# A change to a kernel

A Trainium2 kernel in raw Bass for eight cores. Each change is traced through the code before it is run; then its result is given, and at the end why.

## The inputs

From the reference program:

~~~python
D_MODEL = 1024
BATCH = 8
SEQ = 2048
DEPTH = 2
DEC_BATCH = 32
DEC_SEQ = 32
PAST_LEN = 1024
CHUNK = 64
LEFT_CHUNKS = 8
BAND = (LEFT_CHUNKS + 1) * CHUNK
Q_BLOCK = 128
HEAD_DIM = 64
A_HEADS = D_MODEL // (2 * HEAD_DIM)
B_HEADS = D_MODEL // HEAD_DIM
D_FF = 4 * D_MODEL
REL_CLIP = 128
ROPE_THETA = 10000.0
EPS = 1e-6
NEG_INF = -1e30
N_A = DEPTH // 2
N_B = DEPTH - N_A
def setup_inputs(seed: int = 0) -> dict:
    key = jax.random.key(seed)
    ks = jax.random.split(key, 20)
    f32 = jnp.float32
    lb = min(LEFT_CHUNKS * CHUNK, PAST_LEN)
    def nrm(k, shape, scale):
        return jax.random.normal(k, shape, f32) * scale
    return {
        "x_prompt": nrm(ks[0], (BATCH, SEQ, D_MODEL), 1.0),
        "x_sample": nrm(ks[1], (DEC_BATCH, DEC_SEQ, D_MODEL), 1.0),
        "cache_a_k": nrm(ks[2], (N_A, DEC_BATCH, PAST_LEN, A_HEADS, 2 * HEAD_DIM), 1.0),
        "cache_a_v": nrm(ks[3], (N_A, DEC_BATCH, PAST_LEN, A_HEADS, 2 * HEAD_DIM), 1.0),
        "cache_b_k": nrm(ks[4], (DEC_BATCH, lb, B_HEADS, HEAD_DIM), 1.0),
        "cache_b_v": nrm(ks[5], (DEC_BATCH, lb, B_HEADS, HEAD_DIM), 1.0),
        "g_attn": 1.0 + nrm(ks[6], (DEPTH, D_MODEL), 0.02),
        "w_a_qkv": nrm(ks[7], (N_A, D_MODEL, 3 * D_MODEL), D_MODEL ** -0.5),
        "a_lambda": nrm(ks[8], (N_A, 4, HEAD_DIM), 0.1),
        "a_subln": 1.0 + nrm(ks[9], (N_A, 2 * HEAD_DIM), 0.02),
        "w_a_o": nrm(ks[10], (N_A, D_MODEL, D_MODEL), D_MODEL ** -0.5),
        "g_kv": 1.0 + nrm(ks[11], (D_MODEL,), 0.02),
        "w_kv": nrm(ks[12], (D_MODEL, 2 * D_MODEL), D_MODEL ** -0.5),
        "w_b_q": nrm(ks[13], (N_B, D_MODEL, D_MODEL), D_MODEL ** -0.5),
        "b_rel": nrm(ks[14], (N_B, B_HEADS, 2 * REL_CLIP + 1), 0.5),
        "w_b_o": nrm(ks[15], (N_B, D_MODEL, D_MODEL), D_MODEL ** -0.5),
        "g_mlp": 1.0 + nrm(ks[16], (DEPTH, D_MODEL), 0.02),
        "w_ff1": nrm(ks[17], (DEPTH, D_MODEL, D_FF), D_MODEL ** -0.5),
        "w_ff2": nrm(ks[18], (DEPTH, D_FF, D_MODEL), 0.5 * D_FF ** -0.5),
        "g_final": 1.0 + nrm(ks[19], (D_MODEL,), 0.02),
    }
~~~

## The kernel

This version passes the check below. Parts that the changes do not touch are left out, as marked.

~~~python
import math
from collections import defaultdict
from contextlib import ExitStack
import numpy as np
import concourse.bass as bass
import concourse.mybir as mybir
from concourse.bass_utils import run_bass_kernel_spmd
F32 = mybir.dt.float32
BF16 = mybir.dt.bfloat16
AF = mybir.ActivationFunctionType
ALU = mybir.AluOpType
AX = mybir.AxisListType
D = 1024
SEQ = 2048
NT = 17
NTOK = NT * 128
PAST = 1024
DFF = 4096
EPS = 1e-6
# ... lines 20 to 23 left out
LAM0 = 0.8 - 0.6 * math.exp(-0.3 * 0)
# ... lines 25 to 29 left out
    def __init__(self, sem, step=1):
        self.sem = sem
        self.step = step
        self.total = 0
        self.base = 0
    def up(self):
        self.total += self.step
        return self.sem, self.step
    def at(self, k):
        return self.base + k * self.step
    def next_phase(self):
        self.base = self.total
def prompt_steps(layer):
    steps = []
    for j in range(4):
# ... lines 45 to 51 left out
        for n, kb in enumerate(kbs):
# ... lines 53 to 61 left out
def plan_a0():
# ... lines 63 to 69 left out
    ns, total = len(steps), 8 * 136
    count = 8 * ns
    last = {}
    for g in range(count):
        last[9 * (g // ns) + steps[g % ns]["j"]] = g
    need = {}
# ... lines 76 to 101 stand in the diff
                tau += 1
            elif mm < mark[g]:
                mm += 1
                if mm in ends:
                    pairs[g].append(ends.index(mm))
            else:
                break
    done, turns, turn_of = defaultdict(list), defaultdict(list), {}
    for f, g in last.items():
# ... lines 111 to 117 stand in the diff
(A0_STEPS, A0_NS, A0_G, A0_LAST, A0_MARK, A0_TURN_MARK, A0_TURN_STEP, A0_PAIRS, A0_TURN_AT, A0_DONE, A0_TURNS, A0_TURN_OF) = plan_a0()
A0_NTURN = len(A0_TURN_MARK)
def build_nc():
    nc = bass.Bass("TRN2", target_bir_lowering=False)
    def din(name, shape):
        return nc.dram_tensor(name, list(shape), F32, kind="ExternalInput").ap()
# ... lines 124 to 157 left out
    with ExitStack() as es:
        sigs = []
        def sig(name, step=1):
            s = Sig(es.enter_context(nc.semaphore(name)), step)
            sigs.append(s)
            return s
# ... lines 164 to 166 left out
        def sbuf(stack, name, shape, dt):
            uniq[0] += 1
            return stack.enter_context(nc.sbuf_tensor("%s_%d" % (name, uniq[0]), list(shape), dt))
        def psum(name, shape, dt):
            return es.enter_context(nc.psum_tensor(name, list(shape), dt))
# ... lines 172 to 183 left out
        neglam = sbuf(es, "neglam", [128, 1], F32)
        gsubr = sbuf(es, "gsubr", [128, 128], F32)
        PS_S = [psum("pss0", [128, 2, 512], F32), psum("pss1", [128, 2, 512], F32)]
        PS_O = psum("pso", [128, 4, 512], F32)
# ... lines 188 to 191 left out
        def obank(k):
            return PS_O[:, k, :]
        cs_in, pat_in, lamb_in, gsub_in = dsig("cs_in"), dsig("pat_in"), dsig("lamb_in"), dsig("gsub_in")
        x_in = [dsig("x_in%d" % t) for t in range(NT)]
        ss_clear, sq_done, var_done, root_done, rstd_done = sig("ss_clear"), sig("sq_done"), sig("var_done"), sig("root_done"), sig("rstd_done")
        grow_in, xn_done, xt_done, a_done = dsig("grow_in"), sig("xn_done"), sig("xt_done"), sig("a_done")
        w_in = [dsig("w_in%d" % i) for i in range(4)]
        lam_step, lam_exp = sig("lam_step"), sig("lam_exp")
        q_done, qprod_done, qlow_done, qhigh_done, qt_done, b_done = sig("q_done"), sig("qprod_done"), sig("qlow_done"), sig("qhigh_done"), sig("qt_done"), sig("b_done")
        wkv_in = [dsig("wkv_in0"), dsig("wkv_in1")]
        kv_done, kprod_done, krot_done = sig("kv_done"), sig("kprod_done"), sig("krot_done")
        kst_done, vst_done, k16_done, v_done = sig("kst_done"), sig("vst_done"), sig("k16_done"), sig("v_done")
        ktr_done, kt_done = sig("ktr_done"), sig("kt_done")
        turn_done, turned = sig("turn_done"), sig("turned")
        kout = [dsig("kout%d" % i) for i in range(4)]
# ... lines 207 to 213 stand in the diff
        ckt_done, ckc_done, sqk_done, ssb_done, sexp_done, spv_done = (
            sig("ckt_done"), sig("ckc_done"), sig("sqk_done"), sig("ssb_done"), sig("sexp_done"), sig("spv_done"))
        proj_done, h_done = sig("proj_done"), sig("h_done")
        w1_in = [dsig("w1_in0"), dsig("w1_in1")]
        w2_in = [dsig("w2_in0"), dsig("w2_in1")]
        up_done, relu_done, h1_done, down_done = sig("up_done"), sig("relu_done"), sig("h1_done"), sig("down_done")
        ext_in, ext_done, rep_out = dsig("ext_in"), sig("ext_done"), dsig("rep_out")
        ys_done = sig("ys_done")
# ... lines 222 to 225 left out
        def act_squares(e, t, junk):
            e.activation(out=junk[:], in_=h[:, t, :], func=AF.Square, accum_out=ss[:, t:t + 1]).then_inc(*sq_done.up())
        def dve_clear_ss(e):
            e.memset(ss[:], 0.0).then_inc(*ss_clear.up())
        def dve_rstd(e):
            e.wait_ge(sq_done.sem, sq_done.at(NT))
            e.tensor_scalar(rstd[:], ss[:], 1.0 / D, EPS, ALU.mult, ALU.add).then_inc(*var_done.up())
            e.wait_ge(root_done.sem, root_done.at(1))
            e.reciprocal(rstd[:], rstd[:]).then_inc(*rstd_done.up())
# ... lines 235 to 237 left out
        def dve_norm_rows(e, xn, grow, k0):
            for t in range(NT):
# ... lines 240 to 242 left out
                e.scalar_tensor_tensor(xn[k % 2][:], h[:, t, :], rstd[:, t:t + 1], grow[:], ALU.mult, ALU.mult).then_inc(*xn_done.up())
# ... lines 244 to 253 left out
        def act_norm_rows(e, k0):
            for t in range(NT):
                k = k0 + t
                e.wait_ge(xt_done.sem, xt_done.at(k + 1))
                e.activation(out=A[:, :, t * 128:(t + 1) * 128], in_=sbank16(k % 2, 0).rearrange("p (k c) -> p k c", k=8),
                             func=AF.Copy).then_inc(*a_done.up())
# ... lines 260 to 263 left out
        def phase_q0(B, grow, xn, junk, Wq, tcq, tsq, qr, lamb, lamt):
            r4 = "p (g c f) -> p g c f"
            with nc.Block() as block:
                @block.sync
                def _(e):
# ... lines 269 to 273 left out
                    e.dma_start(out=gsubr[:], in_=asub_d.partition_broadcast(128)).then_inc(*gsub_in.up())
# ... lines 275 to 292 left out
                def _(e):
# ... lines 294 to 296 left out
                    e.tensor_tensor(lamt[:, 0:64], lamb[:, 0:64], lamb[:, 64:128], ALU.mult).then_inc(*lam_step.up())
                    e.tensor_tensor(lamt[:, 64:128], lamb[:, 128:192], lamb[:, 192:256], ALU.mult).then_inc(*lam_step.up())
                    e.wait_ge(lam_step.sem, lam_step.at(2))
                    e.reduce_sum(lams[:, 0:1], lamt[:, 0:64], AX.X).then_inc(*lam_step.up())
                    e.reduce_sum(lams[:, 1:2], lamt[:, 64:128], AX.X).then_inc(*lam_step.up())
                    e.wait_ge(lam_exp.sem, lam_exp.at(1))
                    e.tensor_tensor(neglam[:], lams[:, 3:4], lams[:, 2:3], ALU.subtract).then_inc(*lam_step.up())
# ... lines 304 to 310 stand in the diff
                    dve_norm_rows(e, xn, grow, 0)
                    e.wait_ge(cs_in.sem, cs_in.at(2))
                    for t in range(NT):
                        pb = t % 2
                        cosb = cs[:, t, 0:32].unsqueeze(1).unsqueeze(1).broadcast_to([128, 16, 2, 32])
                        sinb = cs[:, t, 32:64].unsqueeze(1).unsqueeze(1).broadcast_to([128, 16, 2, 32])
# ... lines 317 to 324 left out
                        e.tensor_tensor(tc, src4, cosb, ALU.mult).then_inc(*qprod_done.up())
                        e.tensor_tensor(ts, src4, sinb, ALU.mult).then_inc(*qprod_done.up())
# ... lines 327 to 329 left out
                        e.tensor_tensor(dst4[:, :, 1, :], tc[:, :, 1, :], ts[:, :, 0, :], ALU.add).then_inc(*qhigh_done.up())
                @block.scalar
                def _(e):
# ... lines 333 to 342 left out
                    for t in range(NT):
                        e.wait_ge(qt_done.sem, qt_done.at(t + 1))
                        e.activation(out=B[:, :, t * 128:(t + 1) * 128],
                                     in_=obank(t % 4).bitcast(BF16).rearrange("p (k c) -> p k c", k=8), func=AF.Copy).then_inc(*b_done.up())
# ... lines 347 to 377 left out
        def phase_q1(B, grow, xn, Wq):
            nq = 8 * len(BLOCKS)
            with nc.Block() as block:
# ... lines 381 to 395 left out
                def _(e):
                    act_norm_rows(e, 0)
                    for n_ in range(nq):
                        c, (c0, n) = n_ // len(BLOCKS), BLOCKS[n_ % len(BLOCKS)]
                        e.wait_ge(q_done.sem, q_done.at(n_ + 1))
                        e.activation(out=B[:, c, c0:c0 + n], in_=obank(n_ % 4)[:, 0:n], func=AF.Copy).then_inc(*b_done.up())
# ... lines 402 to 423 left out
        def pe_kv(e, u, Wkv, k16, KT_unused, free_psum):
# ... lines 425 to 435 left out
            def turn(idx):
                P, c0 = kv_place(idx)
                e.wait_ge(k16_done.sem, k16_done.at(u * NKV + idx + 1))
# ... lines 439 to 446 left out
        def dve_kt(e, u, idx, KT):
            P, c0 = kv_place(idx)
            e.wait_ge(ktr_done.sem, ktr_done.at(u * NKV + idx + 1))
            e.tensor_copy(KT[:, c0:c0 + P], kv_slot(idx)[1].bitcast(BF16)[:, 0:P]).then_inc(*kt_done.up())
        def act_vst(e, u, idx, vstage):
# ... lines 452 to 458 left out
            e.activation(out=vstage[idx % 4][0:P, :], in_=kv_slot(idx)[0][0:P, 128:256], func=AF.Copy).then_inc(*vst_done.up())
        def act_k16(e, u, idx, kstage, k16):
# ... lines 461 to 464 left out
            e.activation(out=k16[idx % 4][0:P, :], in_=kstage[idx % len(kstage)][0:P, :], func=AF.Copy).then_inc(*k16_done.up())
# ... lines 466 to 486 left out
            e.dma_start(out=out_k[r0:r0 + P, u * 128:(u + 1) * 128], in_=kstage[idx % nk][0:P, :]).then_inc(*kout[idx % nk].up())
            e.wait_ge(vst_done.sem, vst_done.at(k + 1))
            e.dma_start(out=out_v[r0:r0 + P, u * 128:(u + 1) * 128], in_=vstage[idx % 4][0:P, :]).then_inc(*vout[idx % 4].up())
        def pool_load_wkv(e, u, Wkv, srcs):
            if u >= 2:
# ... lines 492 to 498 stand in the diff
                return PS_O[:, 2 + q % 2, :]
            def f_turn(tau):
                return PS_O[:, 2 + tau % 2, :].bitcast(BF16)
            with nc.Block() as block:
                @block.sync
                def _(e):
                    for q in range(72):
                        v, k = q // 9, q % 9
                        c0, n = pair_cols(k)
                        e.wait_ge(krot_done.sem, krot_done.at(q + 1))
                        e.dma_start(out=ak_d[c0:c0 + n, v * 128:(v + 1) * 128].rearrange("(i p) d -> p i d", p=128),
                                    in_=KST[q % 2][:, 0:n].rearrange("p (i d) -> p i d", d=128)).then_inc(*kout[q % 2].up())
                        e.wait_ge(vst_done.sem, vst_done.at(q + 1))
                        e.dma_start(out=av_d[c0:c0 + n, v * 128:(v + 1) * 128].rearrange("(i p) d -> p i d", p=128),
                                    in_=VST[q % 2][:, 0:n].rearrange("p (i d) -> p i d", d=128)).then_inc(*vout[q % 2].up())
                    for i in range(2):
                        e.wait_ge(kout[i].sem, kout[i].total)
                        e.wait_ge(vout[i].sem, vout[i].total)
                @block.gpsimd
                def _(e):
                    def load_w(v):
                        if v >= 2:
                            e.wait_ge(kv_done.sem, kv_done.at(9 * (v - 1)))
                        for i in range(2):
                            src = wqkv_d[:, D + i * D + v * 128:D + i * D + (v + 1) * 128]
                            e.dma_start(out=W[v % 2][:, :, i * 128:(i + 1) * 128], in_=src.rearrange("(k p) n -> p k n", p=128)).then_inc(*wkv_in[v % 2].up())
                    def load_cache(u):
                        if u:
                            e.wait_ge(pv_done.sem, pv_done.at(A0_NS * u))
                        e.dma_start(out=CK[:], in_=cakt_d[u]).then_inc(*ck_in[0].up())
                        e.dma_start(out=CV[:], in_=cavx_d[u]).then_inc(*cv_in[0].up())
                    def rotate(q):
                        c0, n = pair_cols(q % 9)
# ... lines 532 to 541 stand in the diff
                        e.wait_ge(vst_done.sem, vst_done.at(q + 1))
# ... lines 543 to 559 stand in the diff
                        for f in A0_DONE[g - 1]:
                            if f % 9 == 8 and f // 9 + 1 < 8:
                                load_cache(f // 9 + 1)
                @block.vector
                def _(e):
                    def products(q):
                        c0, n = pair_cols(q % 9)
                        m, t0 = n // 128, 2 * (q % 9)
                        e.wait_ge(kv_done.sem, kv_done.at(q + 1))
                        if q >= 2:
                            e.wait_ge(krot_done.sem, krot_done.at(q - 1))
                        src = f_kv(q)[:, 0:n].rearrange("p (i g f) -> p i g f", i=m, f=32)
                        cosb = cs[:, t0:t0 + m, 0:32].unsqueeze(2).broadcast_to([128, m, 4, 32])
                        sinb = cs[:, t0:t0 + m, 32:64].unsqueeze(2).broadcast_to([128, m, 4, 32])
                        e.tensor_tensor(TC[q % 2][:, 0:n].rearrange("p (i g f) -> p i g f", i=m, f=32), src, cosb, ALU.mult).then_inc(*kprod_done.up())
                        e.tensor_tensor(TS[q % 2][:, 0:n].rearrange("p (i g f) -> p i g f", i=m, f=32), src, sinb, ALU.mult).then_inc(*kprod_done.up())
                        if q >= 2:
# ... lines 577 to 588 stand in the diff
                            c0, n = pair_cols(tau % 9)
                            ins = e.tensor_copy(KT[tau // 9 % 2][:, c0:c0 + n], f_turn(tau)[:, 0:n])
                        at = 256
                        for f in A0_TURNS[tau]:
                            c0, n = pair_cols(f % 9)
# ... lines 594 to 631 stand in the diff
                    e.memset(half[:], -0.5).then_inc(*zero_done.up())
# ... lines 633 to 651 stand in the diff
                        e.wait_ge(qk_done.sem, qk_done.at(g + 1))
# ... lines 653 to 658 stand in the diff
                    def project(q, i, kc):
                        v, k = q // 9, q % 9
                        if i == 0 and kc == 0:
                            if k == 0:
                                e.wait_ge(wkv_in[v % 2].sem, wkv_in[v % 2].at(2 * (v // 2) + 2))
                            if q >= 2:
# ... lines 665 to 667 left out
                        ins = e.matmul(out, A[:, kc, t * 128:(t + 1) * 128], W[v % 2][:, kc, :].rearrange("p (x d) -> p x d", x=2),
# ... lines 669 to 671 left out
                    def turn(tau):
                        if tau < 72:
                            e.wait_ge(k16_done.sem, k16_done.at(tau + 1))
                            e.wait_ge(vst_done.sem, vst_done.at(tau + 1))
                            c0, n = pair_cols(tau % 9)
                            for i in range(n // 128):
                                ins = e.transpose(f_turn(tau)[:, i * 128:(i + 1) * 128], K16[tau % 2][:, i * 128:(i + 1) * 128], ident[:])
                        else:
                            e.wait_ge(turned.sem, turned.at(tau - 1))
                        at = 256
                        for f in A0_TURNS[tau]:
                            e.wait_ge(on_done.sem, on_done.at(f + 1))
                            for i in range(2 if f % 9 < 8 else 1):
                                ins = e.transpose(f_turn(tau)[:, at:at + 128], ON[f % 4][:, i, :], ident[:])
                                at += 128
                        ins.then_inc(*turn_done.up())
                    def fill(g):
                        while True:
                            tau, m = now["turn"], now["mm"]
# ... lines 691 to 699 left out
                    def scores(g):
                        u, st = g // A0_NS, A0_STEPS[g % A0_NS]
                        s, kt = PS_S[g % 2], KT[u % 2]
                        if st["kind"] == "keys":
# ... lines 704 to 707 left out
                            for b in range(2):
# ... lines 709 to 711 left out
                                for a in range(2):
                                    ins = e.matmul(s[:, a, b * 256:b * 256 + n], kt[64 * a:64 * a + 64, kb * 128:(kb + 1) * 128],
                                                   B[64 * a:64 * a + 64, u, q0:q0 + n], start=True, stop=not st["diag"])
# ... lines 715 to 718 left out
                        elif st["kind"] == "new":
                            e.wait_ge(turned.sem, turned.at(9 * u + 9))
                            e.wait_ge(exp_done.sem, exp_done.at(g - 1))
                            for a in range(2):
                                e.matmul(s[:, a, 0:128], kt[64 * a:64 * a + 64, SEQ:SEQ + 128], B[64 * a:64 * a + 64, u, SEQ:SEQ + 128], start=True, stop=False)
                            for a in range(2):
                                ins = e.matmul(s[:, a, 0:128], mkl[64 * a:64 * a + 64, 1, :], mkr[64 * a:64 * a + 64, 1, :], start=False, stop=True)
                        else:
                            e.wait_ge(ck_in[0].sem, ck_in[0].at(u + 1))
                            e.wait_ge(exp_done.sem, exp_done.at(g - 1))
                            for x in range(2):
                                c0 = SEQ + 32 * (st["i"] + x)
                                for b in range(8):
                                    for a in range(2):
                                        ins = e.matmul(s[:, a, x * 256 + b * 32:x * 256 + b * 32 + 32],
                                                       CK[64 * a:64 * a + 64, st["i"] + x, b * 128:(b + 1) * 128],
                                                       B[64 * a:64 * a + 64, u, c0:c0 + 32], start=True, stop=True)
                        ins.then_inc(*qk_done.up())
                    def values(g):
                        u, st = g // A0_NS, A0_STEPS[g % A0_NS]
# ... lines 739 to 745 stand in the diff
                            for i in range(2):
                                for b in range(2):
                                    if st["diag"] and b > i:
                                        continue
                                    c = b * 256 + (i * 128 if not (st["diag"] and b) else 0)
                                    for a in range(2):
                                        ins = e.matmul(PS_O[:, i, a * 129:a * 129 + 129], pt[:, a, c:c + 128], vx[:, 2 * st["i"] + b, :],
                                                       start=(st["first"] and b == 0 and a == 0), stop=(st["diag"] and b == i), skip_group_check=True)
                        elif st["kind"] == "new":
                            e.wait_ge(v_done.sem, v_done.at(9 * u + 9))
                            for a in range(2):
                                ins = e.matmul(PS_O[:, 0, a * 129:a * 129 + 129], pt[:, a, 0:128], vx[:, 16, :], start=(a == 0), stop=False, skip_group_check=True)
                        else:
                            e.wait_ge(cv_in[0].sem, cv_in[0].at(u + 1))
                            for b in range(8):
                                for a in range(2):
                                    for x in range(2):
                                        s32 = 32 * (st["i"] + x)
                                        ins = e.matmul(PS_O[s32:s32 + 32, 0, a * 129:a * 129 + 129], pt[:, a, x * 256 + b * 32:x * 256 + b * 32 + 32],
                                                       CV[:, st["i"] + x, b, :], start=False, stop=(b == 7), skip_group_check=True)
                        ins.then_inc(*pv_done.up())
                    e.wait_ge(zero_done.sem, zero_done.at(3))
                    for g in range(-5, 0):
                        fill(g)
                    scores(0)
                    scores(1)
                    for g in range(A0_G):
                        if g + 2 < A0_G:
# ... lines 774 to 780 stand in the diff
            layer_now[0] = 1
            steps = prompt_steps(1)
            NS = len(steps)
            sbufs = [PS_S[0][:], PS_S[1][:], PS_O[:, 2:4, :]]
            with nc.Block() as block:
                @block.sync
                def _(e):
# ... lines 788 to 797 left out
                    for i in range(4):
                        if kout[i].total > kout[i].base:
                            e.wait_ge(kout[i].sem, kout[i].total)
                        e.wait_ge(vout[i].sem, vout[i].total)
                @block.gpsimd
                def _(e):
                    def wkv(u):
                        pool_load_wkv(e, u, Wkv, [wkv_d[:, u * 128:(u + 1) * 128], wkv_d[:, D + u * 128:D + (u + 1) * 128]])
                    def load(u, s):
# ... lines 807 to 809 left out
                        e.dma_start(out=CK[s % 2][:], in_=cbk_d[s, :, u * 128:(u + 1) * 128].rearrange("(b p) d -> p b d", p=128)).then_inc(*ck_in[s % 2].up())
                        for a in range(2):
                            vv = cbv_d[s, :, u * 128 + 64 * a:u * 128 + 64 * a + 64].rearrange("(b p) d -> p b d", p=128)
                            e.dma_start(out=CV[s % 2][:, :, a, 64 * a:64 * a + 64], in_=vv).then_inc(*cv_in[s % 2].up())
                    e.memset(V[:], 0.0).then_inc(*zero_done.up())
                    e.memset(Vs[:], 0.0).then_inc(*zero_done.up())
                    for i in range(2):
                        e.memset(CV[i][:], 0.0).then_inc(*zero_done.up())
# ... lines 818 to 820 left out
                    for u in range(8):
                        e.wait_ge(g_in.sem, g_in.at(2 * u + 2))
                        e.tensor_tensor(G[:], G[:], Mk[:].unsqueeze(1).broadcast_to([128, 2, GW]), ALU.add).then_inc(*g_done.up())
# ... lines 824 to 836 left out
                def _(e):
                    def bias(u, n):
# ... lines 839 to 848 left out
                        e.scalar_tensor_tensor(SB[n % 2][:, :, c0:c1], sbufs[n % 3][:, :, c0:c1], 0.125,
                                               G[:, :, u0 + c0:u0 + c1], ALU.mult, ALU.add).then_inc(*sb_done.up())
                    def finish(u, j):
# ... lines 852 to 854 left out
                        if f:
                            e.wait_ge(o_done.sem, o_done.at(f))
                        e.tensor_copy(T5[:, 0:n], obank(0)[:, 0:n]).then_inc(*fin_dve.up())
                        e.wait_ge(fin_act.sem, fin_act.at(2 * f + 2))
                        e.wait_ge(fin_dve.sem, fin_dve.at(f + 1))
                        e.tensor_tensor(B[:, u, col0:col0 + n], T5[:, 0:n], T1[0][:, 0:n], ALU.mult).then_inc(*o_done.up())
                    def sample_bias(u, s):
# ... lines 862 to 867 left out
                        for a in range(2):
                            bS, sb_ = sbank(s % 2, 1 - a), SB[s % 2]
                            gs = G[:, a, 128:640].rearrange("p (s x) -> p s x", x=128)[:, :, 0:32]
                            e.scalar_tensor_tensor(sb_[:, a, 0:128].rearrange("p (s x) -> p s x", x=32),
                                                   bS[:, 0:128].rearrange("p (s x) -> p s x", x=32), 0.125, gs,
                                                   ALU.mult, ALU.add).then_inc(*ssb_done.up())
                            e.scalar_tensor_tensor(sb_[0:32, a, 256:288], bS[0:32, 256:288], 0.125, G[0:32, a, 0:32],
                                                   ALU.mult, ALU.add).then_inc(*ssb_done.up())
                    for u in range(8):
# ... lines 877 to 880 left out
                        for n, st in enumerate(steps):
                            if n + 2 < NS:
                                bias(u, n + 2)
                            if st["final"]:
                                e.wait_ge(pv_done.sem, pv_done.at(u * NS + n + 1))
# ... lines 886 to 891 left out
                def _(e):
                    def weights(u, n):
# ... lines 894 to 897 left out
                        if k >= 3:
                            e.wait_ge(pv_done.sem, pv_done.at(k - 2))
                        e.activation(out=PT[n % 3][:, :, c0:c1], in_=SB[n % 2][:, :, c0:c1], func=AF.Exp).then_inc(*exp_done.up())
                    def inverse(u, j):
# ... lines 902 to 904 left out
                        if f:
                            e.wait_ge(o_done.sem, o_done.at(f))
                        e.activation(out=t1, in_=obank(1)[:, 0:n], func=AF.Ln).then_inc(*fin_act.up())
                        e.wait_ge(fin_act.sem, fin_act.at(2 * f + 1))
                        e.activation(out=t1, in_=t1, func=AF.Exp, scale=-1.0).then_inc(*fin_act.up())
                    def keys(u, s):
# ... lines 911 to 914 left out
                        e.activation(out=CKT[s % 2][:], in_=sbank16(s % 2, 0)[:, 0:512], func=AF.Copy).then_inc(*ckc_done.up())
# ... lines 916 to 923 left out
                    for u in range(8):
                        for idx in range(NKV):
# ... lines 926 to 928 left out
                            if k >= 2:
                                e.wait_ge(k16_done.sem, k16_done.at(k - 1))
# ... lines 931 to 933 left out
                            e.activation(out=kstage[idx % 2][0:P, :], in_=kv_slot(idx)[0][0:P, 0:128], func=AF.Copy).then_inc(*kst_done.up())
# ... lines 935 to 939 left out
                        for n, st in enumerate(steps):
                            if n + 2 < NS:
                                weights(u, n + 2)
                            if st["final"]:
                                e.wait_ge(pv_done.sem, pv_done.at(u * NS + n + 1))
# ... lines 945 to 956 left out
                def _(e):
# ... lines 958 to 968 left out
                    def values(u, n):
# ... lines 970 to 975 left out
                        if first and j:
                            f = u * 5 + j - 1
                            e.wait_ge(fin_dve.sem, fin_dve.at(f + 1))
                            e.wait_ge(fin_act.sem, fin_act.at(2 * f + 1))
# ... lines 980 to 982 left out
                        e.matmul(obank(1)[:, c0:c1], epat[:, 1, :], pt[:, 1, c0:c1], start=False, stop=final).then_inc(*pv_done.up())
# ... lines 984 to 1007 left out
                    def sample_values(u, s):
# ... lines 1009 to 1012 left out
                        if s == 0:
                            f = u * 5 + 3
                            e.wait_ge(fin_dve.sem, fin_dve.at(f + 1))
                            e.wait_ge(fin_act.sem, fin_act.at(2 * f + 1))
# ... lines 1017 to 1027 left out
                    for u in range(8):
                        def free_psum(e):
                            if u:
                                e.wait_ge(fin_dve.sem, fin_dve.at(u * 5))
                                e.wait_ge(fin_act.sem, fin_act.at(2 * u * 5 - 1))
# ... lines 1033 to 1052 left out
        def phase_out(B, Wo, junk, src, wsig):
            with nc.Block() as block:
# ... lines 1055 to 1069 left out
                def _(e):
                    dve_clear_ss(e)
                    for t in range(NT):
                        e.wait_ge(proj_done.sem, proj_done.at(t + 1))
                        e.tensor_tensor(h[:, t, :], PS_S[t % 2][:].rearrange("p a n -> p (a n)"), h[:, t, :], ALU.add).then_inc(*h_done.up())
# ... lines 1075 to 1085 left out
        def phase_mlp(l, grow, xn, junk, W1, W2, H1, RL, ext):
# ... lines 1087 to 1089 left out
            with nc.Block() as block:
# ... lines 1091 to 1100 left out
                def _(e):
# ... lines 1102 to 1108 left out
                    def squares(i):
                        c0, n = BLOCKS[work[i][1]]
                        if i >= 2:
                            e.wait_ge(down_done.sem, down_done.at(downs[i - 1]))
                        for fc in range(8):
                            e.wait_ge(relu_done.sem, relu_done.at(i * 8 + fc + 1))
                            e.tensor_tensor(H1[i % 2][:, fc, 0:n], RL[fc % 2][:, 0:n], RL[fc % 2][:, 0:n], ALU.mult).then_inc(*h1_done.up())
# ... lines 1116 to 1150 left out
                def _(e):
# ... lines 1152 to 1157 left out
                    for i, (fg, bi) in enumerate(work):
                        for tt in range(tiles[i]):
# ... lines 1160 to 1163 left out
                            e.tensor_tensor(h[:, t, :], PS_S[t % 2][:].rearrange("p a n -> p (a n)"), h[:, t, :], ALU.add).then_inc(*h_done.up())
# ... lines 1165 to 1167 left out
                    def up(i):
                        fg, bi = work[i]
                        c0, n = BLOCKS[bi]
                        if bi == 0:
                            e.wait_ge(w1_in[fg % 2].sem, w1_in[fg % 2].at(4 * (fg // 2) + 4))
                        if fg == 0:
                            e.wait_ge(a_done.sem, a_done.at((c0 + n) // 128))
                        for fc in range(8):
                            k = i * 8 + fc
                            if k >= 4:
                                e.wait_ge(relu_done.sem, relu_done.at(k - 3))
                            for kc in range(8):
                                ins = e.matmul(obank(fc % 4)[:, 0:n], W1[fg % 2][:, kc, fc * 128:(fc + 1) * 128], A[:, kc, c0:c0 + n],
                                               start=(kc == 0), stop=(kc == 7))
                            ins.then_inc(*up_done.up())
# ... lines 1183 to 1207 left out
        def phase_y(grow, ys):
            with nc.Block() as block:
                @block.sync
                def _(e):
# ... lines 1212 to 1215 left out
                    for i in range(3):
                        e.wait_ge(y_out[i].sem, y_out[i].total)
                @block.vector
                def _(e):
                    e.wait_ge(grow_in.sem, grow_in.at(1))
                    for t in range(NT):
                        if t >= 3:
                            e.wait_ge(y_out[t % 3].sem, y_out[t % 3].at(t // 3))
                        e.scalar_tensor_tensor(ys[t % 3][:], h[:, t, :], rstd[:, t:t + 1], grow[:], ALU.mult, ALU.mult).then_inc(*ys_done.up())
        for layer in range(2):
            with ExitStack() as es_l:
                B = sbuf(es_l, "B%d" % layer, [128, 8, NTOK], BF16)
                with ExitStack() as es_q:
# ... lines 1229 to 1232 left out
                    if layer == 0:
# ... lines 1234 to 1238 left out
                        phase_q0(B, grow, xn, junk, Wq, tcq, tsq, qr, lamb, lamt)
                    else:
                        phase_q1(B, grow, xn, Wq)
                with ExitStack() as es_a:
                    def ring(name, n, shape, dt):
                        return [sbuf(es_a, "%s%d" % (name, i), shape, dt) for i in range(n)]
                    if layer == 0:
                        KT = ring("KT", 2, [128, NTOK], BF16)
                        Vx = ring("Vx", 2, [128, NT, 129], BF16)
                        PT = ring("PT", 3, [128, 2, 512], BF16)
# ... lines 1249 to 1258 stand in the diff
                        VST = ring("VST", 2, [128, 256], F32)
# ... lines 1260 to 1266 stand in the diff
                        Vs = sbuf(es_a, "Vs", [32, 4, 2, 128], BF16)
                        PT = ring("PT", 3, [128, 2, 512], BF16)
                        T1 = ring("T1", 1, [128, 512], F32)
                        CK = ring("CK", 2, [128, 4, 128], BF16)
                        CV = ring("CV", 2, [128, 4, 2, 128], BF16)
                        CKT = ring("CKT", 2, [128, 512], BF16)
                        PTs = ring("PTs", 2, [128, 2, 256], BF16)
                        PTn = ring("PTn", 2, [32, 2, 32], BF16)
                        Wkv = ring("Wkv", 2, [128, 8, 256], BF16)
                        kstage = ring("kst", 2, [128, 128], F32)
                        vstage = ring("vst", 4, [128, 128], F32)
                        k16 = ring("k16_", 4, [128, 128], BF16)
                        T5 = sbuf(es_a, "T5", [128, 512], F32)
                        SB = ring("SB", 2, [128, 2, 512], F32)
                        G = sbuf(es_a, "G", [128, 2, GW], F32)
                        Mk = sbuf(es_a, "Mk", [128, GW], F32)
                        phase_a1(B, KT, V, Vs, PT, T1, T5, SB, G, Mk, CK, CV, CKT, PTs, PTn, Wkv, kstage, vstage, k16)
                with ExitStack() as es_o:
                    Wo = sbuf(es_o, "Wo", [128, 8, D], BF16)
                    junk = sbuf(es_o, "junko", [128, D], BF16)
                    phase_out(B, Wo, junk, wao_d if layer == 0 else wbo_d, w_in[2 + layer])
# ... lines 1288 to 1302 left out
def _const_tables():
    half = 32
# ... lines 1305 to 1372 left out
~~~

## The check

Each version is built for the chip and then run in the instruction-level simulator with its race detector on. The run must end, and the outputs must be finite and agree with the reference within bounds. A version can fail by a data race, a semaphore race, a deadlock, NaN or inf, wrong values, a read of memory that it has not written, or a refusal by the build. The simulator fills memory that was never written with NaN and refuses most reads of bytes that still belong to an earlier tile.

## Change 1, to the kernel above

~~~diff
--- before.py
+++ after.py
@@ -76,26 +76,26 @@
     for u in range(8):
         for k in range(9):
             g = u * ns + (k * (k + 1) // 2 + k if k < 8 else 36) - 3
-            need[g] = max(need.get(g, 0), min(total, 136 * u + 16 * (k + 1) - (8 if k == 8 else 0) + 12))
+            need[g] = max(need.get(g, 0), min(total, 136 * u + 16 * (k + 1) - (8 if k == 8 else 0) + 10))
     weight = [2.5 if steps[g % ns]["first"] else 1.0 for g in range(count)]
     whole = sum(weight[:count - 20])
-    mark = {-5: 16, -4: 27, -3: 32, -2: 43}
+    mark = {-5: 16, -4: 25, -3: 32, -2: 41}
     m, w = 50, 0.0
     for g in range(-1, count):
         w += weight[g] if g >= 0 else 0.0
         m = max(m, need.get(g, 0), min(total, round(50 + (total - 50) * w / whole)))
         mark[g] = m
-    for g in range(count, count + 3):
+    for g in range(count, count + 5):
         mark[g] = total
     for g in range(count - 2, -1, -1):
         mark[g] = max(mark[g], mark[g + 1] - 7)
     ends = [136 * (q // 9) + min(16 * (q % 9 + 1), 136) for q in range(72)]
     full = min(g for g in mark if mark[g] >= total)
-    turn_mark = [min(total, x + (8 if q % 9 == 7 else 12)) for q, x in enumerate(ends)] + [total] * 3
-    turn_step = [-5] * 71 + [full + 2, count - 14, count - 7, count + 2]
+    turn_mark = [min(total, x + (8 if q % 9 == 7 else 10)) for q, x in enumerate(ends)] + [total] * 3
+    turn_step = [-5] * 71 + [full + 2, count - 14, count - 7, count + 4]
     pairs, turn_at = defaultdict(list), defaultdict(list)
     mm = tau = 0
-    for g in range(-5, count + 3):
+    for g in range(-5, count + 5):
         while True:
             if tau < len(turn_mark) and turn_mark[tau] <= mm and turn_step[tau] <= g:
                 turn_at[g].append(tau)
@@ -111,7 +111,7 @@
         done[g].append(f)
     step_of = {t: g for g in turn_at for t in turn_at[g]}
     for f in sorted(last):
-        tau = min([t for t in step_of if step_of[t] >= last[f] + 3 and len(turns[t]) < 3] + [len(turn_mark) - 1])
+        tau = min([t for t in step_of if step_of[t] >= last[f] + 4 and len(turns[t]) < 3] + [len(turn_mark) - 1])
         turn_of[f] = tau
         turns[tau].append(f)
     return steps, ns, count, last, mark, turn_mark, turn_step, pairs, turn_at, done, turns, turn_of
@@ -207,7 +207,8 @@
         vout = [dsig("vout%d" % i) for i in range(4)]
         zero_done = sig("zero_done")
         qk_done, sb_done, exp_done, diag_done, pv_done = sig("qk_done"), sig("sb_done"), sig("exp_done"), sig("diag_done"), sig("pv_done")
-        fin_dve, fin_act, fin_pool, on_done, o_done = sig("fin_dve"), sig("fin_act"), sig("fin_pool"), sig("on_done"), sig("o_done")
+        fin_dve, fin_act, on_done, o_done = sig("fin_dve"), sig("fin_act"), sig("on_done"), sig("o_done")
+        diff_done, square_done, sum_done, pow_done = sig("diff_done"), sig("square_done"), sig("sum_done"), sig("pow_done")
         mask_in, g_in, g_done = dsig("mask_in"), dsig("g_in"), sig("g_done")
         ck_in = [dsig("ck_in0"), dsig("ck_in1")]
         cv_in = [dsig("cv_in0"), dsig("cv_in1")]
@@ -304,7 +305,7 @@
                     e.wait_ge(lam_step.sem, lam_step.at(5))
                     e.tensor_scalar(neglam[:], neglam[:], -LAM0, 1.0, ALU.add, ALU.mult)
                     e.wait_ge(gsub_in.sem, gsub_in.at(1))
-                    e.tensor_scalar(gsubr[:], gsubr[:], 1.0 - LAM0, 0.0, ALU.mult, ALU.add)
+                    e.tensor_scalar(gsubr[:], gsubr[:], (1.0 - LAM0) * math.sqrt(128.0), 0.0, ALU.mult, ALU.add)
                     dve_rstd(e)
                     e.wait_ge(rstd_done.sem, rstd_done.at(1))
                     e.wait_ge(grow_in.sem, grow_in.at(1))
@@ -492,7 +493,7 @@
                 e.wait_ge(kv_done.sem, kv_done.at((u - 1) * NKV))
             for i, src in enumerate(srcs):
                 e.dma_start(out=Wkv[u % 2][:, :, i * 128:(i + 1) * 128], in_=src.rearrange("(k p) n -> p k n", p=128)).then_inc(*wkv_in[u % 2].up())
-        def phase_a0(B, KT, Vx, PT, W, CK, CV, OC, TM, ON, OF, TC, TS, KST, VST, K16, S4, half):
+        def phase_a0(B, KT, Vx, PT, W, CK, CV, OC, SQ, ON, TC, TS, KST, VST, K16, S4, half):
             def pair_cols(k):
                 return (k * 256, 256) if k < 8 else (SEQ, 128)
             def f_kv(q):
@@ -532,10 +533,13 @@
                         tc, ts, dst = [x[q % 2][:, 0:n].rearrange("p (g c f) -> p g c f", c=2, f=32) for x in (TC, TS, KST)]
                         e.wait_ge(kprod_done.sem, kprod_done.at(2 * q + 2))
                         if q >= 2:
-                            e.wait_ge(k16_done.sem, k16_done.at(q - 1))
                             e.wait_ge(kout[q % 2].sem, kout[q % 2].at(q // 2))
                         e.tensor_tensor(dst[:, :, 0, :], tc[:, :, 0, :], ts[:, :, 1, :], ALU.subtract)
                         e.tensor_tensor(dst[:, :, 1, :], tc[:, :, 1, :], ts[:, :, 0, :], ALU.add).then_inc(*krot_done.up())
+                        e.wait_ge(krot_done.sem, krot_done.at(q + 1))
+                        if q >= 2:
+                            e.wait_ge(turn_done.sem, turn_done.at(q - 1))
+                        e.tensor_copy(K16[q % 2][:, 0:n], KST[q % 2][:, 0:n]).then_inc(*k16_done.up())
                     def values16(q):
                         v, k = q // 9, q % 9
                         c0, n = pair_cols(k)
@@ -543,17 +547,26 @@
                         if v >= 2:
                             e.wait_ge(pv_done.sem, pv_done.at(A0_NS * (v - 1)))
                         e.tensor_copy(Vx[v % 2][:, 2 * k:2 * k + n // 128, 0:128], VST[q % 2][:, 0:n].rearrange("p (i d) -> p i d", d=128)).then_inc(*v_done.up())
+                    def squares(f):
+                        n = 2 if f % 9 < 8 else 1
+                        e.wait_ge(diff_done.sem, diff_done.at(4 * f + 4))
+                        if f:
+                            e.wait_ge(sum_done.sem, sum_done.at(f))
+                        e.tensor_tensor(SQ[:, 0:n, :], OC[f % 2][:, 0:n, 0:129], OC[f % 2][:, 0:n, 0:129], ALU.mult).then_inc(*square_done.up())
                     def power(f):
-                        e.wait_ge(fin_dve.sem, fin_dve.at(6 * f + 6))
-                        e.tensor_tensor(S4[f % 2][:, 6:8], S4[f % 2][:, 4:6], half[:], ALU.pow).then_inc(*fin_pool.up())
+                        e.wait_ge(sum_done.sem, sum_done.at(f + 1))
+                        e.tensor_tensor(S4[f % 2][:, 6:8], S4[f % 2][:, 4:6], half[:], ALU.pow).then_inc(*pow_done.up())
                     load_w(0)
                     load_w(1)
                     load_cache(0)
-                    for g in range(-5, A0_G + 3):
+                    for g in range(-5, A0_G + 5):
+                        for q in A0_PAIRS[g]:
+                            rotate(q)
                         for f in A0_DONE[g - 1]:
+                            squares(f)
+                        for f in A0_DONE[g - 2]:
                             power(f)
                         for q in A0_PAIRS[g]:
-                            rotate(q)
                             values16(q)
                             if q % 9 == 8 and q // 9 + 2 < 8:
                                 load_w(q // 9 + 2)
@@ -577,12 +590,6 @@
                             e.wait_ge(v_done.sem, v_done.at(q - 1))
                             e.wait_ge(vout[q % 2].sem, vout[q % 2].at(q // 2))
                         e.tensor_copy(VST[q % 2][:, 0:n], f_kv(q)[:, 256:256 + n]).then_inc(*vst_done.up())
-                    def keys16(q):
-                        c0, n = pair_cols(q % 9)
-                        e.wait_ge(krot_done.sem, krot_done.at(q + 1))
-                        if q >= 2:
-                            e.wait_ge(turn_done.sem, turn_done.at(q - 1))
-                        e.tensor_copy(K16[q % 2][:, 0:n], KST[q % 2][:, 0:n]).then_inc(*k16_done.up())
                     def turned_out(tau):
                         e.wait_ge(turn_done.sem, turn_done.at(tau + 1))
                         if tau < 72:
@@ -594,38 +601,31 @@
                             ins = e.tensor_copy(B[:, f // 9, c0:c0 + n], f_turn(tau)[:, at:at + n])
                             at += n
                         ins.then_inc(*turned.up())
-                    def end_block(f):
+                    def differ(f):
                         n = 2 if f % 9 < 8 else 1
-                        oc, tm, of, s4 = OC, TM, OF[f % 2], S4[f % 2]
-                        e.wait_ge(pv_done.sem, pv_done.at(A0_LAST[f] + 1))
-                        if f:
-                            e.wait_ge(fin_dve.sem, fin_dve.at(6 * f))
-                        e.tensor_copy(oc[:, 0:n, :], PS_O[:, 0:n, 0:258]).then_inc(*fin_dve.up())
-                        e.wait_ge(fin_dve.sem, fin_dve.at(6 * f + 1))
+                        oc, s4 = OC[f % 2], S4[f % 2]
+                        e.wait_ge(fin_act.sem, fin_act.at(f + 1))
                         if f >= 2:
                             e.wait_ge(on_done.sem, on_done.at(f - 1))
-                        e.reciprocal(s4[:, 0:2 * n].rearrange("p (i a) -> p i a", a=2), oc[:, 0:n, 128:258:129]).then_inc(*fin_dve.up())
-                        e.wait_ge(fin_dve.sem, fin_dve.at(6 * f + 2))
+                        e.reciprocal(s4[:, 0:n], oc[:, 0:n, 257]).then_inc(*diff_done.up())
+                        e.wait_ge(diff_done.sem, diff_done.at(4 * f + 1))
+                        e.scalar_tensor_tensor(s4[:, 2:2 + n], oc[:, 0:n, 128], neglam[:, 0:1], s4[:, 0:n], ALU.mult, ALU.mult).then_inc(*diff_done.up())
+                        e.wait_ge(diff_done.sem, diff_done.at(4 * f + 2))
+                        e.tensor_scalar(oc[:, 0:n, 128], oc[:, 0:n, 128], math.sqrt(128 * EPS), 1.0, ALU.mult, ALU.mult).then_inc(*diff_done.up())
                         for i in range(n):
-                            ins = e.tensor_scalar(tm[:, i, :], oc[:, i, 129:257], s4[:, 2 * i + 1:2 * i + 2], neglam[:, 0:1], ALU.mult, ALU.mult)
-                        ins.then_inc(*fin_dve.up())
-                        e.wait_ge(fin_dve.sem, fin_dve.at(6 * f + 3))
-                        for i in range(n):
-                            ins = e.scalar_tensor_tensor(of[:, i, :], oc[:, i, 0:128], s4[:, 2 * i:2 * i + 1], tm[:, i, :], ALU.mult, ALU.add)
-                        ins.then_inc(*fin_dve.up())
-                        e.wait_ge(fin_dve.sem, fin_dve.at(6 * f + 4))
-                        for i in range(n):
-                            ins = e.scalar_tensor_tensor(tm[:, i, :], of[:, i, :], 1.0 / 128, of[:, i, :], ALU.mult, ALU.mult, accum_out=s4[:, 4 + i:5 + i])
-                        ins.then_inc(*fin_dve.up())
-                        e.wait_ge(fin_dve.sem, fin_dve.at(6 * f + 5))
-                        e.tensor_scalar(s4[:, 4:6], s4[:, 4:6], EPS, 1.0, ALU.add, ALU.mult).then_inc(*fin_dve.up())
+                            ins = e.scalar_tensor_tensor(oc[:, i, 0:128], oc[:, i, 129:257], s4[:, 2 + i:3 + i], oc[:, i, 0:128], ALU.mult, ALU.add)
+                        ins.then_inc(*diff_done.up())
+                    def add_squares(f):
+                        n = 2 if f % 9 < 8 else 1
+                        e.wait_ge(square_done.sem, square_done.at(f + 1))
+                        e.reduce_sum(S4[f % 2][:, 4:4 + n], SQ[:, 0:n, :], AX.X).then_inc(*sum_done.up())
                     def scale_block(f):
                         n = 2 if f % 9 < 8 else 1
-                        e.wait_ge(fin_pool.sem, fin_pool.at(f + 1))
+                        e.wait_ge(pow_done.sem, pow_done.at(f + 1))
                         if f >= 4:
                             e.wait_ge(turn_done.sem, turn_done.at(A0_TURN_OF[f - 4] + 1))
                         for i in range(n):
-                            ins = e.scalar_tensor_tensor(ON[f % 4][:, i, :], OF[f % 2][:, i, :], S4[f % 2][:, 6 + i:7 + i], gsubr[:], ALU.mult, ALU.mult)
+                            ins = e.scalar_tensor_tensor(ON[f % 4][:, i, :], OC[f % 2][:, i, 0:128], S4[f % 2][:, 6 + i:7 + i], gsubr[:], ALU.mult, ALU.mult)
                         ins.then_inc(*on_done.up())
                     for i in range(2):
                         e.memset(S4[i][:], 1.0)
@@ -633,19 +633,25 @@
                     for i in range(2):
                         e.memset(Vx[i][:, :, 128:129], 1.0).then_inc(*zero_done.up())
                     e.wait_ge(zero_done.sem, zero_done.at(3))
-                    for g in range(-5, A0_G + 3):
-                        for f in A0_DONE[g - 1]:
-                            end_block(f)
-                        for q in A0_PAIRS[g - 1]:
-                            keys16(q)
+                    for g in range(-5, A0_G + 5):
                         for tau in A0_TURN_AT[g]:
                             turned_out(tau)
                         for q in A0_PAIRS[g]:
                             products(q)
+                        for f in A0_DONE[g - 1]:
+                            differ(f)
                         for f in A0_DONE[g - 2]:
+                            add_squares(f)
+                        for f in A0_DONE[g - 3]:
                             scale_block(f)
                 @block.scalar
                 def _(e):
+                    def take_block(f):
+                        n = 2 if f % 9 < 8 else 1
+                        e.wait_ge(pv_done.sem, pv_done.at(A0_LAST[f] + 1))
+                        if f >= 2:
+                            e.wait_ge(on_done.sem, on_done.at(f - 1))
+                        e.activation(out=OC[f % 2][:, 0:n, :], in_=PS_O[:, 0:n, 0:258], func=AF.Copy).then_inc(*fin_act.up())
                     for g in range(A0_G):
                         st = A0_STEPS[g % A0_NS]
                         n = st["cols"]
@@ -653,6 +659,9 @@
                         if g >= 3:
                             e.wait_ge(pv_done.sem, pv_done.at(g - 2))
                         e.activation(out=PT[g % 3][:, :, 0:n], in_=PS_S[g % 2][:, :, 0:n], func=AF.Exp, scale=0.125).then_inc(*exp_done.up())
+                        for f in A0_DONE[g - 1]:
+                            take_block(f)
+                    take_block(71)
                 @block.tensor
                 def _(e):
                     now = dict(mm=0, turn=0)
@@ -739,7 +748,7 @@
                         f, pt, vx = 9 * u + st["j"], PT[g % 3], Vx[u % 2]
                         e.wait_ge(exp_done.sem, exp_done.at(g + 1))
                         if st["first"] and f:
-                            e.wait_ge(fin_dve.sem, fin_dve.at(6 * (f - 1) + 1))
+                            e.wait_ge(fin_act.sem, fin_act.at(f))
                         if st["kind"] == "keys":
                             if st["i"] == st["j"]:
                                 e.wait_ge(v_done.sem, v_done.at(9 * u + st["i"] + 1))
@@ -774,7 +783,7 @@
                             scores(g + 2)
                         fill(g)
                         values(g)
-                    for g in range(A0_G, A0_G + 3):
+                    for g in range(A0_G, A0_G + 5):
                         fill(g)
             next_phase()
         def phase_a1(B, KT, V, Vs, PT, T1, T5, SB, G, Mk, CK, CV, CKT, PTs, PTn, Wkv, kstage, vstage, k16):
@@ -1249,10 +1258,9 @@
                         W = ring("W", 2, [128, 8, 256], BF16)
                         CK = sbuf(es_a, "CK", [128, 4, PAST], BF16)
                         CV = sbuf(es_a, "CV", [128, 4, 8, 129], BF16)
-                        OC = sbuf(es_a, "OC", [128, 2, 258], F32)
-                        TM = sbuf(es_a, "TM", [128, 2, 128], F32)
+                        OC = ring("OC", 2, [128, 2, 258], F32)
+                        SQ = sbuf(es_a, "SQ", [128, 2, 129], F32)
                         ON = ring("ON", 4, [128, 2, 128], BF16)
-                        OF = ring("OF", 2, [128, 2, 128], F32)
                         TC = ring("TC", 2, [128, 256], F32)
                         TS = ring("TS", 2, [128, 256], F32)
                         KST = ring("KST", 2, [128, 256], F32)
@@ -1260,7 +1268,7 @@
                         K16 = ring("K16", 2, [128, 256], BF16)
                         S4 = ring("S4", 2, [128, 8], F32)
                         half = sbuf(es_a, "half", [128, 2], F32)
-                        phase_a0(B, KT, Vx, PT, W, CK, CV, OC, TM, ON, OF, TC, TS, KST, VST, K16, S4, half)
+                        phase_a0(B, KT, Vx, PT, W, CK, CV, OC, SQ, ON, TC, TS, KST, VST, K16, S4, half)
                     else:
                         KT = sbuf(es_a, "KT", [128, NTOK], BF16)
                         V = sbuf(es_a, "V", [128, 16, 2, 128], BF16)
~~~

### Trace

1. The hunks in order.
   - `plan_a0`: turn offset 12→10, `mark` at -4 and -2, tail 3→5 steps, `turn_step` end `count + 4`, and block-to-turn distance 3→4.
   - Semaphores: `fin_pool` goes; `diff_done`, `square_done`, `sum_done`, `pow_done` come.
   - `gsubr` gains a factor sqrt(128).
   - `phase_a0` signature: `SQ` in; `TM` and `OF` out.
   - Pool: `rotate` also makes K16 and loses its `k16_done` wait; new `squares`; `power` moves to `A0_DONE[g - 2]`.
   - DVE: `keys16` and `end_block` go; `differ` and `add_squares` come; `scale_block` moves to `g - 3`.
   - ACT: `take_block` copies PS_O banks 0 and 1 to OC[f%2].
   - PE: `values` waits on `fin_act`, and the tail has five fills.
   - Buffers: OC becomes a ring of 2, with SQ [128,2,129] added.

2. Arithmetic. Column 128 of each half is the softmax sum l0 or l1. `differ` forms o0 + o1·(neglam·l0/l1), which is l0 times the old result. Column 128 becomes l0·sqrt(128·EPS), so 129 squares sum to l0²·128·(mean+EPS). The power -0.5 and sqrt(128) in `gsubr` give the old normalised value; l0 cancels.

3. Schedule. Each block j has j+1 steps and the last has 3, taking `ns` as 39 (36 prompt steps, one new, two cache). Thus `last` is 0,2,5,9,14,20,27,35,38, then 39,41,44. Does a turn share a step with its own pair? DVE runs `turned_out` before `products`, so that would be a cycle. The backward pass `mark[g + 1] - 7` limits steps from g=1 on to 7 matmuls. A pair ending inside a step leaves mm at most end+6, below end+8 and end+10. The slope is about 2.62 per weight, so mark[0] is about 57 after 50, also a step of 7.

4. The negative steps: pair 0 ends at 16 in step -5; turn 0 (26) and pair 1 (32) fall in step -3; turn 1 (42) and pair 2 (48) fall in step -1. No pair shares a step with its own turn. `need` uses 10 as `turn_mark` does, and the linear mark exceeds it (66 against 58 at g=2).

5. The end. G=312 and `full` comes out at 291. Pair 70 ends at 1080, before step 291 begins at 1081 or more, so turn 70 at 291 is separate. Turns 71 to 74 lie at 293, 298, 305 and 316. Blocks 68 to 71 end at 293, 300, 308, 311; with +4 they go to turns 72, 73, 74, 74. None of 72 to 74 is empty, so `ins` exists in each. `scale_block(71)` is at DVE step 314, before PE step 316, and the Pool, DVE and PE loops reach 316.

6. Pipeline of f. ACT copies it after exp(last+1). DVE `differ` is at last+1, Pool `squares` at last+1, DVE `add_squares` at last+2, Pool `power` at last+2, DVE scale at last+3. Can adjacent blocks 8 (38) and 9 (39) lock? Pool step 40 runs `squares(9)` and then `power(8)`. The first waits diff 40 and sum 9: DVE step 40 does `differ(9)`, then `add_squares(8)`, which needs `squares(8)` from Pool step 39. DVE step 41 does `add_squares(9)`, then `scale_block(8)`, with `power(8)` already reachable. It runs.

7. ACT against PE. `take_block(10)` at ACT 42 waits `on_done` 9, meaning block 8 scaled at DVE 41. DVE 41 needs at most PE fill(41), which PE reaches because exp(41) precedes this take. In general last[f]-last[f-2] must be at least 3; the least is 3 (41-38). The last copy is the explicit `take_block(71)`. PE's first `values` of block f waits `fin_act.at(f)`, so block f-1 has left banks 0 and 1 before they are overwritten.

8. ON ring. `scale_block(f)` waits the turn of f-4. The tight cases: f=12 (48) with f-4=8 (38) needs a turn in steps 42 to 51; f=11 needs one in 39 to 47. Turns come 16 matmuls apart, about 4 to 7 steps, so windows of nine hold one. Up to three blocks per turn fill bf16 columns 256 to 1023, exactly the bank.

9. `rotate` dropped `k16_done.at(q - 1)`. Is KST[q%2] overwritten while the K16 copy of q-2 still reads it? PE's turn(q-2) waits `k16_done` q-1 and precedes project(q), since end+10 (or +8 for k=7) is no later than the start of q. Then kv_done, `products` and `kprod_done` lead to `rotate(q)`. The order therefore holds through PE. The DMA read is held by `kout`.

10. The new Pool copy reads KST written by Pool. The Trainium skill's GPSIMD page says consecutive Pool instructions do not order the cores; here `krot_done.at(q + 1)` is waited, and the partitions are each core's own. K16's previous reader is waited through `turn_done.at(q - 1)`.

11. Same-engine hazards in `differ`. There are four increments: reciprocal, ratio, column scale, last sum. The ratio waits 4f+1; the column scale and the sums start after 4f+2, so s4[2:4] is complete and the old column 128 has been read. `squares` waits 4f+4, covering the column scale. The VectorE page warns that DRAIN does not protect a dependent read; each dependent pair here has its wait.

12. Reuse. SQ is rewritten only after `sum_done.at(f)`. OC[f%2] is rewritten after `on_done.at(f - 1)`, which follows the squares and the scaling of f-2. S4[4:6] was read by power(f-2), already waited by scale_block(f-2), before `add_squares(f)` (43 against 41 for f=10). With n=1, column 5 holds the memset or an older positive sum.

13. Legality and space. Pool touches only SBUF; ACT reads PSUM in fp32. `reduce_sum` maps [128,n,129] to [128,n]. Space changes by +2064+1032-1024-2048 = 24 bytes. Three semaphores are added net. The printed `phase_a1` lines use `at`, relative to the phase base, or a signal's `total`, and none uses `fin_pool`.

14. No fault survives. The riskiest new access is Pool's KST overwrite without the removed wait, closed by PE's `e.wait_ge(k16_done.sem, k16_done.at(tau + 1))` ahead of project(q). The second risk is the lengthened pipeline, closed by the gap counts in steps 6 to 8. The forecast is that the check passes; the left-out lines of `fill` are the remaining uncertainty.

Verdict before the run: it passes the check (chance of passing: 87 in 100).

### Result

The version passed the check. It also gave the right result on a Trainium2 chip.

## Why change 1 passed

A near version deadlocked:

~~~text
DeadlockException: Deadlock detected!
simulate(): machine quiescent with 5 timeline(s) still parked — deadlock:
  Core 0: DVE waits for an instruction of its own.
  Core 0: DVE is stuck at I-2746 (EventSemaphore, just before kernel.py:611): fin_dve (Sem169) is 45 and must be >= 46. DVE I-2747 (TensorScalarPtr, kernel.py:611) would add 1, but comes 1 instruction after this wait, on the same engine; 354 more instructions would add to it.
[cut]
~~~

From that version to this one:

~~~diff
--- before.py
+++ after.py
@@ -208,5 +208,6 @@
         zero_done = sig("zero_done")
         qk_done, sb_done, exp_done, diag_done, pv_done = sig("qk_done"), sig("sb_done"), sig("exp_done"), sig("diag_done"), sig("pv_done")
-        fin_dve, fin_act, fin_pool, on_done, o_done = sig("fin_dve"), sig("fin_act"), sig("fin_pool"), sig("on_done"), sig("o_done")
+        fin_dve, fin_act, on_done, o_done = sig("fin_dve"), sig("fin_act"), sig("on_done"), sig("o_done")
+        diff_done, square_done, sum_done, pow_done = sig("diff_done"), sig("square_done"), sig("sum_done"), sig("pow_done")
         mask_in, g_in, g_done = dsig("mask_in"), dsig("g_in"), sig("g_done")
         ck_in = [dsig("ck_in0"), dsig("ck_in1")]
@@ -549,11 +550,11 @@
                     def squares(f):
                         n = 2 if f % 9 < 8 else 1
-                        e.wait_ge(fin_dve.sem, fin_dve.at(5 * f + 4))
+                        e.wait_ge(diff_done.sem, diff_done.at(4 * f + 4))
                         if f:
-                            e.wait_ge(fin_dve.sem, fin_dve.at(5 * f))
-                        e.tensor_tensor(SQ[:, 0:n, :], OC[f % 2][:, 0:n, 0:129], OC[f % 2][:, 0:n, 0:129], ALU.mult).then_inc(*fin_pool.up())
+                            e.wait_ge(sum_done.sem, sum_done.at(f))
+                        e.tensor_tensor(SQ[:, 0:n, :], OC[f % 2][:, 0:n, 0:129], OC[f % 2][:, 0:n, 0:129], ALU.mult).then_inc(*square_done.up())
                     def power(f):
-                        e.wait_ge(fin_dve.sem, fin_dve.at(5 * f + 5))
-                        e.tensor_tensor(S4[f % 2][:, 6:8], S4[f % 2][:, 4:6], half[:], ALU.pow).then_inc(*fin_pool.up())
+                        e.wait_ge(sum_done.sem, sum_done.at(f + 1))
+                        e.tensor_tensor(S4[f % 2][:, 6:8], S4[f % 2][:, 4:6], half[:], ALU.pow).then_inc(*pow_done.up())
                     load_w(0)
                     load_w(1)
@@ -607,19 +608,19 @@
                         if f >= 2:
                             e.wait_ge(on_done.sem, on_done.at(f - 1))
-                        e.reciprocal(s4[:, 0:n], oc[:, 0:n, 257]).then_inc(*fin_dve.up())
-                        e.wait_ge(fin_dve.sem, fin_dve.at(5 * f + 1))
-                        e.scalar_tensor_tensor(s4[:, 2:2 + n], oc[:, 0:n, 128], neglam[:, 0:1], s4[:, 0:n], ALU.mult, ALU.mult).then_inc(*fin_dve.up())
-                        e.wait_ge(fin_dve.sem, fin_dve.at(5 * f + 2))
-                        e.tensor_scalar(oc[:, 0:n, 128], oc[:, 0:n, 128], math.sqrt(128 * EPS), 1.0, ALU.mult, ALU.mult).then_inc(*fin_dve.up())
+                        e.reciprocal(s4[:, 0:n], oc[:, 0:n, 257]).then_inc(*diff_done.up())
+                        e.wait_ge(diff_done.sem, diff_done.at(4 * f + 1))
+                        e.scalar_tensor_tensor(s4[:, 2:2 + n], oc[:, 0:n, 128], neglam[:, 0:1], s4[:, 0:n], ALU.mult, ALU.mult).then_inc(*diff_done.up())
+                        e.wait_ge(diff_done.sem, diff_done.at(4 * f + 2))
+                        e.tensor_scalar(oc[:, 0:n, 128], oc[:, 0:n, 128], math.sqrt(128 * EPS), 1.0, ALU.mult, ALU.mult).then_inc(*diff_done.up())
                         for i in range(n):
                             ins = e.scalar_tensor_tensor(oc[:, i, 0:128], oc[:, i, 129:257], s4[:, 2 + i:3 + i], oc[:, i, 0:128], ALU.mult, ALU.add)
-                        ins.then_inc(*fin_dve.up())
+                        ins.then_inc(*diff_done.up())
                     def add_squares(f):
                         n = 2 if f % 9 < 8 else 1
-                        e.wait_ge(fin_pool.sem, fin_pool.at(2 * f + 1))
-                        e.reduce_sum(S4[f % 2][:, 4:4 + n], SQ[:, 0:n, :], AX.X).then_inc(*fin_dve.up())
+                        e.wait_ge(square_done.sem, square_done.at(f + 1))
+                        e.reduce_sum(S4[f % 2][:, 4:4 + n], SQ[:, 0:n, :], AX.X).then_inc(*sum_done.up())
                     def scale_block(f):
                         n = 2 if f % 9 < 8 else 1
-                        e.wait_ge(fin_pool.sem, fin_pool.at(2 * f + 2))
+                        e.wait_ge(pow_done.sem, pow_done.at(f + 1))
                         if f >= 4:
                             e.wait_ge(turn_done.sem, turn_done.at(A0_TURN_OF[f - 4] + 1))
~~~

The riskiest place is the pair of adjacent blocks 8 and 9, ending at steps 38 and 39. At DVE step 40 the loop runs `differ(9)` and only then `add_squares(8)`. A wait inside `differ(9)` must therefore not count an increment that `add_squares(8)` makes.

In the passing code the line is `e.wait_ge(diff_done.sem, diff_done.at(4 * f + 1))`. Only `differ` raises `diff_done`, four times a block, so after `differ(8)` it is 36, the reciprocal of block 9 makes 37, and 4·9+1 = 37 is met. `sum_done` is counted separately.

The near version counted both on `fin_dve`, five a block. After `differ(8)` it was 5·8+4 = 44; the reciprocal of 9 made 45; the wait was `fin_dve.at(5 * f + 1)`, 46 for f=9. The missing count came from `add_squares(8)`, later on the same in-order queue. The message says "45 and must be >= 46", with the next DVE instruction `TensorScalarPtr`. f=9 is derived from 46 and is not named in the message.

The rule comes from the code and the message: a cumulative count per block holds only if the increments are issued in the order that the formula assumes.

The trace in hindsight. The forecast was right. Step 6 decided it: it ran step 40 as `differ(9)`, then `add_squares(8)`, with diff 40 and sum 9, the order on which the near version stuck; step 11 adds the four increments per block.

Step 8 is false in "Turns come 16 matmuls apart": around the first value's end the marks are 122, 136, 146, so 14 and 10 occur too. Its "about 4 to 7 steps" is also too narrow: by the plan's arithmetic the turn marks 178, 194 and 210 fall in steps 36, 39 and 42, which are 3 apart; a shorter gap only helps. It also says "windows of nine": 42 to 51 for f=12 is ten. The ring still holds.

The pass settles the open doubt about the left-out lines of `fill`, on which steps 9 and 14 rest. Step 13 judges `phase_a1` by its printed lines only.

To carry over. When a software-pipelined stage is split so that one block's late part is issued after the next block's early part, check each cumulative wait formula against the real issue order at the closest two blocks, and see which stage supplies every increment it counts.
